# A change to a kernel

A Trainium2 kernel in raw Bass. Each change is traced through the code before it is run; then its result is given, and at the end why.

## The inputs

From the reference program:

~~~python
D_MODEL = 1024
BATCH = 1
SEQ = 512
DEPTH = 2
N_EVEN = (DEPTH + 1) // 2
N_ODD = DEPTH // 2
ALPHA = (2 * DEPTH) ** 0.25
BETA = (8 * DEPTH) ** -0.25
LN_EPS = 1e-5
MLSTM_HEADS = 4
RET_HEADS = 4
HEAD_DIM = D_MODEL // 8
MLSTM_W = MLSTM_HEADS * HEAD_DIM
RET_W = RET_HEADS * HEAD_DIM
CHUNK = 128
CONV_WIDTH = 4
IN0_SPLITS = (MLSTM_W, 2 * MLSTM_W, 3 * MLSTM_W, 4 * MLSTM_W,
              4 * MLSTM_W + MLSTM_HEADS, 4 * MLSTM_W + 2 * MLSTM_HEADS,
              4 * MLSTM_W + 2 * MLSTM_HEADS + RET_W,
              4 * MLSTM_W + 2 * MLSTM_HEADS + 2 * RET_W,
              4 * MLSTM_W + 2 * MLSTM_HEADS + 3 * RET_W)
IN0_COLS = 4 * MLSTM_W + 2 * MLSTM_HEADS + 4 * RET_W
DIL_HEADS = 8
DIL_DH = D_MODEL // 16
DIL_W = DIL_HEADS * DIL_DH
DIL_CONFIGS = ((128, 1), (512, 4), (2048, 16))
IN1_COLS = len(DIL_CONFIGS) * 3 * DIL_W
N_EXPERTS = 32
N_GROUPS = 4
EXPERTS_PER_GROUP = N_EXPERTS // N_GROUPS
TOP_K = 2
D_EXPERT = D_MODEL // 4
MOE_BLOCK = 128
def setup_inputs(seed: int = 0) -> dict:
    key = jax.random.key(seed)
    ks = jax.random.split(key, 18)
    f32 = jnp.float32
    def nrm(k, shape, scale):
        return jax.random.normal(k, shape, f32) * scale
    return {
        "x": nrm(ks[0], (BATCH, SEQ, D_MODEL), 1.0),
        "w_in_even": nrm(ks[1], (N_EVEN, D_MODEL, IN0_COLS), D_MODEL ** -0.5),
        "i_bias": nrm(ks[2], (N_EVEN, MLSTM_HEADS), 0.1),
        "f_bias": jnp.linspace(3.0, 6.0, MLSTM_HEADS)[None] + nrm(ks[3], (N_EVEN, MLSTM_HEADS), 0.1),
        "conv_w": nrm(ks[4], (N_EVEN, CONV_WIDTH, 2 * MLSTM_W), CONV_WIDTH ** -0.5),
        "conv_b": nrm(ks[5], (N_EVEN, 2 * MLSTM_W), 0.02),
        "mlstm_norm_g": 1.0 + nrm(ks[6], (N_EVEN, MLSTM_W), 0.02),
        "ret_norm_g": 1.0 + nrm(ks[7], (N_EVEN, RET_W), 0.02),
        "w_out_even": nrm(ks[8], (N_EVEN, MLSTM_W + RET_W, D_MODEL), (MLSTM_W + RET_W) ** -0.5 * BETA),
        "w_in_odd": nrm(ks[9], (N_ODD, D_MODEL, IN1_COLS), D_MODEL ** -0.5),
        "w_out_odd": nrm(ks[10], (N_ODD, DIL_W, D_MODEL), DIL_W ** -0.5 * BETA),
        "router_w": nrm(ks[11], (D_MODEL, N_EXPERTS), D_MODEL ** -0.5),
        "router_bias": nrm(ks[12], (N_EXPERTS,), 0.01),
        "w_gate": nrm(ks[13], (DEPTH, N_EXPERTS, D_MODEL, D_EXPERT), D_MODEL ** -0.5),
        "w_up": nrm(ks[14], (DEPTH, N_EXPERTS, D_MODEL, D_EXPERT), D_MODEL ** -0.5),
        "w_down": nrm(ks[15], (DEPTH, N_EXPERTS, D_EXPERT, D_MODEL), D_EXPERT ** -0.5 * BETA),
        "ln_g": 1.0 + nrm(ks[16], (DEPTH, 2, D_MODEL), 0.02),
        "ln_b": nrm(ks[17], (DEPTH, 2, D_MODEL), 0.02),
    }
def setup_inputs(seed=0):
    import zlib
    import numpy as np
    out = dict(_drawn_inputs(seed))
    spreads = {}
    factors = {'i_bias': 200.0, 'conv_b': 3.12, 'ret_norm_g': 3.468}
    for name, (base, spread) in spreads.items():
        noise = np.random.default_rng([zlib.crc32(name.encode()), seed]).standard_normal(out[name].shape)
        drawn = base * np.exp(spread * noise) if base else spread * noise
        out[name] = __import__('jax').numpy.asarray(drawn.astype(out[name].dtype))
    for name, factor in factors.items():
        out[name] = (out[name] * factor).astype(out[name].dtype)
    return out
~~~

## The kernel

This version passes the check below. Parts that the changes do not touch are left out, as marked.

~~~python
import concourse.bass as bass
from concourse import mybir
from contextlib import ExitStack, contextmanager
class Count:
    def __init__(self, eng, name="count"):
        self.eng, self.reg = eng, eng.alloc_register(name)
    def wait(self, sem, value, met):
        self.eng.reg_mov(self.reg, value)
        value = self.eng.snap(self.reg)
        self.eng.wait_ge(met, 1)
        self.eng.wait_ge(sem, value)
class Order:
    def __init__(self, eng, sem, count=None):
        self.eng, self.sem, self.n, self.loop = eng, sem, 0, None
        self.count = count or Count(eng)
    def __call__(self, ins, plain=False):
# ... lines 17 to 19 left out
        if plain:
            self.count.wait(self.sem, value, self.sem)
# ... lines 22 to 24 left out
    def rolled(self, i, per_iter, iters):
        start = self.n
        self.loop, self.n = i * per_iter + start, 0
        yield
        assert self.n == per_iter, f"{self.n} links per iteration, not {per_iter}"
        self.loop, self.n = None, start + per_iter * iters
def trunk(nc, x, w_in_even, i_bias, f_bias, conv_w, conv_b, mlstm_norm_g, ret_norm_g, w_out_even,
# ... lines 32 to 35 left out
    ds = bass.ds
    P = 128
    T, D = x.shape[1], x.shape[2]
    NT, KT = T // P, D // P
    HD = D // 8
    NH = 4
    VW = HD + 1
    DH = D // 16
# ... lines 44 to 61 left out
    with ctx:
# ... lines 63 to 67 left out
            def take(self, name, shape, dt):
                n = 1
                for s in shape[1:]:
                    n *= s
                n *= 2 if dt == bf16 else 4
                t = nc.alloc_sbuf_tensor_at(name, shape, dt, offset=self.at)
                self.at += (n + 31) // 32 * 32
                assert self.at <= self.end, name
                return t
        const = Zone(BASE, 18 * KB)
        ident = const.take("ident", [P, P], f32)
        dist = const.take("dist", [P, T], f32)
        mask = const.take("mask", [P, P], f32)
        near = const.take("near", [P, 2, 256], f32)
        before = const.take("before", [P, P], bf16)
# ... lines 83 to 90 left out
        nslope = const.take("nslope", [P, 8], f32)
# ... lines 92 to 101 left out
        one = const.take("one", [P, 1], f32)
# ... lines 103 to 111 left out
        mbd = [z.take(f"mbd{i}", [P, NT, P], f32) for i in range(2)]
        hm = [z.take(f"hm{i}", [P, NT, HD], f32) for i in range(2)]
        z = Zone(XZ, 32 * KB)
# ... lines 115 to 121 stand in the diff
        bv = z.take("bv", [P, 8, 3 * NCOL], f32)
        cmp = z.take("cmp", [1, NBLK, E], f32)
        R = BASE + 66 * KB
# ... lines 125 to 142 left out
        q3 = z.take("q3", [P, 3, 4, T], f32)
        k3 = z.take("k3", [P, 3, 4, T], f32)
        v3 = z.take("v3", [P, 3, NT, 8 * DH], f32)
        ms = z.take("ms", [P, 2, NT, 8], f32)
        dn = z.take("dn", [P, 2, NT, 8], f32)
# ... lines 148 to 152 left out
        mm = [z.take(f"mm{i}", [P, NT], f32) for i in range(2)]
        nm = [z.take(f"nm{i}", [P, NT], f32) for i in range(2)]
# ... lines 155 to 207 left out
        bank = [ctx.enter_context(nc.psum_tensor(f"bank{i}", [P, 512], f32)) for i in range(8)]
        h_rows = [nc.dram_tensor(f"h_rows{i}", [T, D], f32).ap() for i in range(2)]
        y_rows = [nc.dram_tensor(f"y_rows{i}", [2 * T, D], f32).ap() for i in range(2)]
        SR = 8 * DH + 16
        far = nc.dram_tensor("far_rows", [T, SR], f32).ap()
        def sem(name):
            return ctx.enter_context(nc.semaphore(name))
# ... lines 215 to 217 left out
        consts = sem("consts_ready")
# ... lines 219 to 221 left out
        unit_done = sem("unit_done")
        ev_a, ev_d = sem("evacuated_act"), sem("evacuated_dve")
# ... lines 224 to 248 left out
        (xg_tr, xgt_a, xgt_d, gu_done, sg_ready, hh_ready, ht_tr, ht_sb, dn_done, ya_ready,
         yd_ready, idx_ready, moe_done) = (
            [sem(f"{s}{l}") for l in range(2)] for s in
            ("xg_transposed", "xgt_ready_act", "xgt_ready_dve", "gate_up_done", "silu_ready",
             "hidden_ready", "hidden_transposed", "hidden_t_ready", "down_done", "y_ready_act",
# ... lines 254 to 260 stand in the diff
            ("odd_weights_t", "odd_wt_act", "odd_wt_dve", "odd_out", "odd_out_kept"))
        far_out, far_in = sem("far_rows_stored"), sem("far_rows_loaded")
        mx_ready, we_ready, wn_ready, far_scaled, yo_ready = (sem(s) for s in
# ... lines 264 to 270 left out
        def perm(ap):
# ... lines 272 to 274 left out
        def _(sp):
# ... lines 276 to 279 left out
            def load_ln(n):
                if n:
                    sp.wait_ge(ln_out, 4 * n)
                for i, w in enumerate((ln_g, ln_b)):
                    sp.dma_start(lngb[:, i, :], w[n // 2, n % 2:n % 2 + 1, :].to_broadcast([P, D]))\
# ... lines 285 to 289 left out
            def expert_weights(l):
                sp.wait_ge(blk_ready, l + 1)
                iters = sp.value_load(ni[0:1, 1:2], min_val=1, max_val=NBLK // 4)
                with sp.Fori(0, iters) as it:
                    for par in range(2):
                        e = [sp.value_load(be[0:1, ds(4 * it + 2 * par + b, 1)], min_val=0, max_val=E - 1)
                             for b in range(2)]
                        sp.wait_ge(gu_done[l], 2 * it + par + 1)
                        for b in range(2):
                            for i, w in enumerate((w_gate, w_up)):
                                sp.dma_start(
                                    wgu[:, par, b, i, :, :].rearrange("p k f -> p (k f)"),
                                    w[l][ds(e[b], 1)].rearrange("a (p k) f -> p (a k f)", p=P))\
# ... lines 303 to 341 left out
            for hp in range(4):
                sp.wait_ge(oe_ready, 4 * hp + 4 + 2)
                sp.dma_start(farv[:, :, 2 * DH * hp:2 * DH * (hp + 1)],
                             q3[:, 1, hp, :].rearrange("p (a c) -> p a c", a=NT)).then_inc(far_out, 16)
            sp.dma_start(farv[:, :, 8 * DH:8 * DH + 8], ms[:, 1, :, :]).then_inc(far_out, 16)
            sp.dma_start(farv[:, :, 8 * DH + 8:], dn[:, 1, :, :]).then_inc(far_out, 16)
            sp.wait_ge(far_out, 6 * 16)
            fart = far.rearrange("(t p) c -> p t c", p=P)
            sp.dma_start(me[:, :, :], fart[:, :, 8 * DH:]).then_inc(far_in, 16)
            sp.dma_start(q3[:, 2, :, :], fart[:, :, 0:8 * DH]).then_inc(far_in, 16)
# ... lines 352 to 361 left out
        def _(pool):
# ... lines 363 to 408 left out
            for c in (0, P):
                last = pool.affine_select(out=near[:, 1, c:c + P], in_=near[:, 1, c:c + P],
                                          compare_op=ALU.is_ge, fill=BIG, base=0, pattern=[[-4, P]],
                                          channel_multiplier=4)
            last.then_inc(consts, 1)
            pool.wait_ge(cw_sb, 1)
            pool.wait_ge(ev_a, 2 + 2)
            pool.wait_ge(ev_d, 2 + 2)
            qk_m = qk[:, 0, :, :, :].rearrange("p a h t -> p (a h) t")
            pool.wait_ge(consts, 1)
# ... lines 419 to 431 left out
            pool.tensor_tensor(og[:, 1, :, :], og[:, 1, :, :],
                               gn[:, 1:2, :].to_broadcast([P, NT, NH * HD]), ALU.mult).then_inc(og_ready, 1)
            pool.wait_ge(og_ready, 1)
            def head_gain(branch, base):
                with pool.Fori(0, 2) as i:
                    if branch == 0:
                        for par in range(2):
                            hd = 2 * i + par
                            pool.wait_ge(d_ready, 2 * i + (base + par + 1))
                            pool.tensor_tensor(
                                mbd[par][:, :, :],
                                mb[:, ds(hd, 1), :].rearrange("p a (j t) -> p (a j) t", t=P),
                                mask[:, None, :].to_broadcast([P, NT, P]), ALU.add).then_inc(mbd_ready, 1)
                    for par in range(2):
                        hd = 2 * i + par
                        pool.wait_ge(yn_ready, 2 * i + (base + par + 1))
                        dst = og[:, branch, :, ds(hd * HD, HD)]
                        other = dst if branch else gn[:, 0:1, ds(hd * HD, HD)].to_broadcast([P, NT, HD])
                        pool.tensor_tensor(dst, hm[par][:, :, :], other, ALU.mult).then_inc(y_done, 1)
# ... lines 451 to 453 left out
            def ln_shift(n):
                pool.wait_ge(ln_in, 32 * (n + 1))
                for t in range(NT):
                    pool.wait_ge(ln_scaled, 4 * n + t + 1)
                    pool.tensor_tensor(h[:, t, :], h[:, t, :], lngb[:, 1, :], ALU.add).then_inc(ln_out, 1)
            def dispatch(l):
                pool.wait_ge(tb_ready, l + 1)
                pool.wait_ge(h_stored, 16 * NT * (l + 1))
                moved = Order(pool, idx_ready[l], link.count)
# ... lines 463 to 481 left out
                with pool.Fori(0, iters) as it, moved.rolled(it, 4, 0):
                    for par in range(2):
                        col = column(2 * it + (par + 2))
                        link.count.wait(xg_tr[l], 2 * it + (par + 1), consts)
                        moved(pool.tensor_copy(gidx[par][:, :], ti[:, ds(col, 1)]), plain=True)
                        gather(par)
                    for par in range(2):
# ... lines 489 to 491 left out
                        link.count.wait(y_out[l][par], 16 * it + 16, consts)
                        moved(pool.tensor_copy(sidx[par][:, :], td[:, ds(col, 1)]), plain=True)
                        scatter(par, yt[par])
                for par in range(2):
                    link.count.wait(xg_in[l][par], 16 * iters + 16, consts)
                    link.count.wait(y_out[l][par], 16 * iters + 16, consts)
                pool.memset(gidx[0][:, :], 0).then_inc(moe_done[l], 1)
            ln_shift(0)
# ... lines 500 to 507 stand in the diff
                wb = w2[:, :, 2 * hp:2 * hp + 2, None].to_broadcast([P, NT, 2, DH])
                pool.tensor_tensor(o2, o2, wb, ALU.mult).then_inc(far_scaled, 1)
            ln_shift(2)
# ... lines 511 to 513 left out
        def _(act):
            link = Order(act, act_o)
            act.sem_inc(ev_a, 2)
# ... lines 517 to 526 left out
            act.dma_start(gn[:, 0, :], mlstm_norm_g.to_broadcast([P, NH * HD])).then_inc(gn_in, 16)
            act.dma_start(gn[:, 1, :], ret_norm_g.to_broadcast([P, NH * HD])).then_inc(gn_in, 16)
            act.dma_start(rw[:, :, :], router_w.rearrange("(k p) e -> p k e", p=P)).then_inc(rw_in, 16)
            act.dma_start(rb[:, :], router_bias.rearrange("(a e) -> a e", a=1).to_broadcast([P, E]))\
               .then_inc(rw_in, 16)
            def split_xt(base, nk):
                for k in range(nk):
                    act.wait_ge(xt_ps, base + k + 1)
                    act.activation(xt_hi[:, k, :], bank[k][:, :], ACT.Copy).then_inc(xt_h, 1)
            def split_unit(u, slot):
                act.wait_ge(raw_in[slot], u * 8 + (16 - 8 * slot) if not isinstance(u, int)
# ... lines 538 to 547 stand in the diff
            split_xt(0, KT)
            for u in range(2):
                split_unit(u, u)
            act.wait_ge(gate_exp, 1)
            link(act.activation(ex[:, :], zf[:, :], ACT.Exp))
            act.activation(ex[:, :], ex[:, :], ACT.Ln, bias=one[0:4, 0:1]).then_inc(gate_ln, 1)
            with act.Fori(0, 2) as j:
                for i in range(4):
                    st = 4 * (i % 2)
                    split_unit(8 * j + (2 * i + 2), 0)
                    if i < 2:
                        dsts = [(qk[:, ds(j, 1), i, b, :].rearrange("p a t -> p (a t)"), bank[st + b][:, :])
                                for b in range(2)]
                    elif i == 2:
                        dsts = [(v[:, ds(j, 1), b, :, 0:HD].rearrange("p a h e -> p (a h) e"),
                                 bank[st + b][:, :].rearrange("p (h e) -> p h e", e=HD)) for b in range(2)]
                    else:
                        dsts = [(og[:, ds(j, 1), b, :].rearrange("p a t -> p (a t)"), bank[st + b][:, :])
                                for b in range(2)]
                    evacuate(4 * j + i, dsts)
                    split_unit(8 * j + (2 * i + 3), 1)
            act.wait_ge(ev_d, 8 + 2)
            act.wait_ge(ev_a, 8 + 2)
# ... lines 571 to 574 left out
            act.wait_ge(consts, 1)
            act.wait_ge(unit_done, 16 + 2)
            act.wait_ge(silu_done, 1)
            def stage_k(branch, hd, par, n):
                act.wait_ge(s_ready, n + 1)
                act.activation(ks[par][:, :], qk[:, branch, 1, ds(hd, 1), :].rearrange("p a t -> p (a t)"),
                               ACT.Copy, scale=SCALE).then_inc(ks_ready, 1)
            with act.Fori(0, 2) as i:
                for par in range(2):
                    stage_k(1, 2 * i + par, par, 2 * i + par)
                for par in range(2):
                    act.wait_ge(pt_ready, 2 * i + (par + 1))
                    act.activation(dd[par][:, 0:T], dist[:, :], ACT.Exp, scale=lgam[:, ds(2 * i + par, 1)])\
                       .then_inc(d_ready, 1)
            act.wait_ge(mb_ps, 1)
            for i in range(NH):
                ins = act.activation(mb[:, i, :], bank[i][:, :], ACT.Copy)
            ins.then_inc(mb_sb, 1)
            act.wait_ge(uc_sb, 1)
            act.activation(en[:, :, :], uc[:, :, 32:32 + NH], ACT.Exp).then_inc(en_sb, 1)
            act.wait_ge(mb_sb, 1)
            with act.Fori(0, 2) as i:
                for par in range(2):
                    stage_k(0, 2 * i + par, par, 2 * i + (NH + par))
                for par in range(2):
                    hd = 2 * i + par
# ... lines 601 to 615 left out
            def ln_normalise(n):
                act.wait_ge(ln_nmr, n + 1)
                for t in range(NT):
                    act.activation(h[:, t, :], h[:, t, :], ACT.Identity, scale=rstd[:, t:t + 1],
                                   bias=nmr[:, t:t + 1]).then_inc(ln_norm, 1)
            def router(l):
                for t in range(NT):
                    act.wait_ge(rt_ps, NT * l + t + 1)
                    for b in range(2):
                        ins = act.activation(ht[:, 4 * b:4 * b + 4, t * P:(t + 1) * P],
                                             bank[2 * (t % 2) + b][:, :].rearrange("p (k t) -> p k t", t=P),
                                             ACT.Copy)
# ... lines 628 to 631 left out
            def experts(l):
                act.wait_ge(tb_ready, l + 1)
                iters = act.value_load(ni[0:1, 1:2], min_val=1, max_val=NBLK // 4)
                def rows_t(q, par):
                    act.wait_ge(xg_tr[l], q + (par + 1))
                    act.wait_ge(gu_done[l], q + (par + 1))
                    act.activation(xgt[par][:, 0:4, :], bank[0][:, :].rearrange("p (k t) -> p k t", t=P),
                                   ACT.Copy).then_inc(xgt_a[l], 1)
# ... lines 640 to 643 left out
                def hidden_t(q, par):
                    act.wait_ge(ht_tr[l], q + (par + 3))
                    act.wait_ge(dn_done[l], q + (par + 1))
                    act.activation(htt[par][:, :, :], bank[4][:, 0:2 * P].rearrange("p (k t) -> p k t", t=P),
                                   ACT.Copy).then_inc(ht_sb[l], 1)
                def y_gated(q, par, it):
                    act.wait_ge(dn_done[l], q + (par + 3))
                    act.wait_ge(y_out[l][par], 16 * it + 16)
                    act.activation(yt[par][:, 0:512], bank[5][:, :], ACT.Copy,
                                   scale=gt[:, ds(q + par, 1)]).then_inc(ya_ready[l], 1)
                with act.Fori(0, iters) as it:
# ... lines 655 to 664 left out
            router(0)
            experts(0)
            ln_normalise(1)
# ... lines 668 to 713 stand in the diff
            split_xt(24, 4)
            ln_normalise(2)
            router(1)
# ... lines 717 to 719 left out
        def _(dve):
            link = Order(dve, dve_o)
            dve.sem_inc(w_lo, 2)
            dve.sem_inc(ev_d, 2)
            dve.sem_inc(pt_ready, 2)
            dve.sem_inc(o_read, 2)
            dve.sem_inc(oe_ready, 2)
# ... lines 727 to 733 left out
                    dve.tensor_tensor(xt_lo[:, k, :], bank[k][:, :], xt_hi[:, k, :], ALU.subtract)\
                       .then_inc(xt_l, 1)
            def split_unit(u, slot):
# ... lines 737 to 746 stand in the diff
                link(dve.tensor_scalar(s, var, EPS, None, ALU.add))
                link(dve.tensor_scalar(y.bitcast(i32), s.bitcast(i32), -0.5, 1597463007.0, ALU.mult, ALU.add))
                for _ in range(3):
                    link(dve.scalar_tensor_tensor(w, y, -0.5, y, ALU.mult, ALU.mult))
                    link(dve.tensor_tensor(w, w, s, ALU.mult))
                    link(dve.scalar_tensor_tensor(y, w, 1.5, y, ALU.add, ALU.mult))
            dve.wait_ge(consts, 1)
# ... lines 754 to 757 left out
            link(dve.scalar_tensor_tensor(rest, rest, -4.0, quarter, ALU.mult, ALU.add))
            link(dve.scalar_tensor_tensor(near[:, 1, P:2 * P], rest, BIG, near[:, 1, P:2 * P], ALU.mult, ALU.add))
# ... lines 760 to 767 left out
            dve.wait_ge(consts, 1)
# ... lines 769 to 774 left out
            link(dve.tensor_scalar(zf[:, :], bank[7][32:36, :], fbias, None, ALU.add))
            link(dve.tensor_copy(mrow[:, :], zf[:, :]))
            dve.scalar_tensor_tensor(zf[:, :], mrow[:, :], -1.0, mrow[:, :], ALU.mult, ALU.min)\
# ... lines 778 to 781 left out
            link(dve.tensor_tensor_scan(mrow[:, :], ex[:, :], zf[:, :], 0.0, ALU.mult, ALU.add))
            link(dve.scalar_tensor_tensor(rows[0:4, :], bank[7][0:4, :], gb[0:4, 0:1], mrow[:, :],
                                          ALU.add, ALU.subtract))
            link(dve.tensor_copy(zf[:, :], mrow[:, :]))
            link(dve.tensor_tensor_scan(mrow[:, :], rows[0:4, :], rows[0:4, :], 0.0, ALU.max, ALU.max))
            dve.scalar_tensor_tensor(rows[32:36, :], zf[:, :], -1.0, mrow[:, :], ALU.mult, ALU.subtract)\
               .then_inc(rows_ready, 1)
            with dve.Fori(0, 2) as j:
                for i in range(4):
                    st = 4 * (i % 2)
                    split_unit(8 * j + (2 * i + 2), 0)
                    if i < 2:
                        dsts = [(qk[:, ds(j, 1), i, b, :].rearrange("p a t -> p (a t)"), bank[st + b][:, :])
                                for b in (2, 3)]
                    elif i == 2:
                        dsts = [(v[:, ds(j, 1), b, :, 0:HD].rearrange("p a h e -> p (a h) e"),
                                 bank[st + b][:, :].rearrange("p (h e) -> p h e", e=HD)) for b in (2, 3)]
                    else:
                        dsts = [(og[:, ds(j, 1), b, :].rearrange("p a t -> p (a t)"), bank[st + b][:, :])
# ... lines 801 to 805 left out
            def weigh(par, n, dec):
# ... lines 807 to 810 left out
                src = (bank[b][:, :], bank[b + 1][:, 0:384], bank[b + 2][:, 0:256], bank[b + 1][:, 384:512])
# ... lines 812 to 843 left out
            with dve.Fori(0, 2) as i, link.rolled(i, 2 * 5 + 4 + 11 + 2, 2):
                for par in range(2):
                    weigh(par, 2 * i + NH, lambda par, kb, w: dd[par][:, OFF[kb]:OFF[kb] + w])
                for par in range(2):
                    hd = 2 * i + par
# ... lines 849 to 868 left out
            def residual(c, half):
                dve.wait_ge(unit_done, c)
                st = 4 * (half if c < 30 else 1 - half)
# ... lines 872 to 874 left out
                ins.then_inc(ev_d, 1)
                return ins
            def layer_norm(n):
# ... lines 878 to 888 left out
                for t in range(NT):
                    dve.wait_ge(ln_norm, 4 * n + t + 1)
                    dve.tensor_tensor(h[:, t, :], h[:, t, :], lngb[:, 0, :], ALU.mult).then_inc(ln_scaled, 1)
            def route(l):
# ... lines 893 to 926 left out
                dve.tensor_tensor(ohs[:, :, :], oh[:, 0, :, :], oh[:, 1, :, :], ALU.add).then_inc(oh_ready, 1)
# ... lines 928 to 972 left out
            def experts(l):
# ... lines 974 to 980 left out
                def hidden(q, par):
                    dve.wait_ge(sg_ready[l], q + (par + 1))
                    dve.wait_ge(ht_tr[l], q + (par + 1))
                    dve.tensor_tensor(hh[par][:, :], sg[par][:, :], bank[2 + par][:, F:2 * F], ALU.mult)\
                       .then_inc(hh_ready[l], 1)
                def y_gated(q, par, it):
                    dve.wait_ge(dn_done[l], q + (par + 3))
                    dve.wait_ge(y_out[l][par], 16 * it + 16)
                    dve.tensor_scalar(yt[par][:, 512:D], bank[6][:, :], gt[:, ds(q + par, 1)], None, ALU.mult)\
                       .then_inc(yd_ready[l], 1)
                with dve.Fori(0, iters) as it:
# ... lines 992 to 998 left out
            def add_experts(l):
                dve.wait_ge(h_stored, 16 * NT * (l + 1))
                for t in range(NT):
                    dve.wait_ge(y2_in[t % 2], 16 * (2 * l + t // 2 + 1))
                    yy = y2[t % 2]
                    link(dve.scalar_tensor_tensor(h[:, t, :], h[:, t, :], ALPHA, yy[:, 0:D], ALU.mult, ALU.add))
                    dve.tensor_tensor(h[:, t, :], h[:, t, :], yy[:, D:2 * D], ALU.add).then_inc(y2_read, 1)
# ... lines 1006 to 1011 left out
            dve.wait_ge(ev_d, 10 + 2)
            layer_norm(0)
            route(0)
            experts(0)
            add_experts(0)
            layer_norm(1)
# ... lines 1018 to 1071 stand in the diff
            link(dve.tensor_tensor(mx[:, :, :], m1, m2, ALU.max))
            link(dve.tensor_tensor(w1[:, :, :], m1, mx[:, :, :], ALU.subtract))
            dve.tensor_tensor(w2[:, :, :], m2, mx[:, :, :], ALU.subtract).then_inc(mx_ready, 1)
            dve.wait_ge(we_ready, 1)
            link(dve.tensor_tensor(dsum[:, :, :], w1[:, :, :], d1, ALU.mult))
            link(dve.tensor_tensor(mx[:, :, :], w2[:, :, :], d2, ALU.mult))
            link(dve.tensor_tensor(dsum[:, :, :], dsum[:, :, :], mx[:, :, :], ALU.add))
            link(dve.reciprocal(dsum[:, :, :], dsum[:, :, :]))
            link(dve.tensor_tensor(w1[:, :, :], w1[:, :, :], dsum[:, :, :], ALU.mult))
            dve.tensor_tensor(w2[:, :, :], w2[:, :, :], dsum[:, :, :], ALU.mult).then_inc(wn_ready, 1)
            def near_out(hp):
                return q3[:, 0, hp, :].rearrange("p (t u c) -> p t u c", t=NT, u=2)
            for hp in range(4):
                ins = dve.tensor_tensor(near_out(hp), near_out(hp),
                                        w1[:, :, 2 * hp:2 * hp + 2, None].to_broadcast([P, NT, 2, DH]), ALU.mult)
            link(ins)
            for hp in range(4):
                dve.wait_ge(far_scaled, hp + 1)
                o2 = q3[:, 2, :, 2 * DH * hp:2 * DH * (hp + 1)].rearrange("p t (u c) -> p t u c", u=2)
                dve.tensor_tensor(near_out(hp), near_out(hp), o2, ALU.add).then_inc(yo_ready, 1)
# ... lines 1092 to 1094 left out
            dve.wait_ge(ev_d, 21 + 2)
# ... lines 1096 to 1101 left out
        def _(pe):
# ... lines 1103 to 1105 left out
            pe.sem_inc(s2_ready, 2)
            pe.sem_inc(o2_ready, 2)
# ... lines 1108 to 1111 left out
            def transpose_tiles(nk, src):
                for k in range(nk):
                    for t in range(NT):
                        ins = pe.transpose(bank[k][:, t * P:(t + 1) * P], src(k, t), ident[:, :])
# ... lines 1116 to 1133 left out
            def chunk(c, a, u, st, x_cols=None):
                pe.wait_ge(ev_d, c + 1)
                if a is not None:
                    pe.wait_ge(ev_a, a + 1)
                for half in range(2):
                    unit(u + half, half, half, lambda i: bank[st + i][:, :], x_cols)
            pe.wait_ge(consts, 1)
# ... lines 1141 to 1165 left out
            pe.wait_ge(ev_a, 8 + 2)
            pe.wait_ge(ev_d, 8 + 2)
# ... lines 1168 to 1171 left out
            def scores(branch, hd, par, n):
# ... lines 1173 to 1175 left out
                dst = (bank[b][:, :], bank[b + 1][:, 0:384], bank[b + 2][:, 0:256], bank[b + 1][:, 384:512])
# ... lines 1177 to 1244 left out
            def experts(l):
# ... lines 1246 to 1265 left out
                def down(q, par, it):
                    pe.wait_ge(hh_ready[l], q + (par + 3))
                    for k in range(2):
                        ins = pe.transpose(bank[4][:, k * P:(k + 1) * P], hh[par][:, k:F:2], ident[:, :])
# ... lines 1270 to 1281 left out
                with pe.Fori(0, iters) as it:
# ... lines 1283 to 1297 left out
            with pe.Fori(1, 3) as g:
                for i in range(2):
                    chunk(2 * g + (10 + i), 2 * g + (8 + i), 4 * g + (U_ODD + 2 * i), 4 * i)
            for g in range(3):
# ... lines 1302 to 1361 stand in the diff
                    ins = pe.transpose(bank[hp][:, t * P:(t + 1) * P], q3[:, 0, hp, t * P:(t + 1) * P], ident[:, :])
                ins.then_inc(xt_ps, 1)
            pe.wait_ge(xt_l, 3 * KT + 4)
# ... lines 1365 to 1385 left out
~~~

## The check

Each version is built for the chip and then run in the instruction-level simulator with its race detector on. The run must end, and the outputs must be finite and agree with the reference within bounds. A version can fail by a data race, a semaphore race, a deadlock, NaN or inf, wrong values, a read of memory that it has not written, or a refusal by the build. The simulator fills memory that was never written with NaN and refuses most reads of bytes that still belong to an earlier tile.

## Change 1, to the kernel above

~~~diff
--- before.py
+++ after.py
@@ -115,7 +115,7 @@
         qz = [z.take(f"qz{i}", [P, 3, T], f32) for i in range(2)]
         sc = [z.take(f"sc{i}", [P, NT, 256], f32) for i in range(2)]
         ptt = [z.take(f"ptt{i}", [P, NT, 256], f32) for i in range(2)]
-        bh = z.take("bh", [P, 2, 256], f32)
+        bh = [z.take(f"bh{i}", [P, 2, 256], f32) for i in range(2)]
         z = Zone(XZ, 32 * KB)
         ht = z.take("ht", [P, KT, T], f32)
         aoh = z.take("aoh", [P, 8, P], f32)
@@ -254,7 +254,7 @@
              "y_ready_dve", "pool_indices", "moe_done"))
         y2_in = [sem("y2_in0"), sem("y2_in1")]
         y2_read = sem("y2_read")
-        qz_zero, bh_ready, qz_ready = sem("qz_zeroed"), sem("bias_ready"), sem("q_staged")
+        bh_ready, qz_ready = sem("bias_ready"), sem("q_staged")
         s2_ready, sb_ready, nm_ready, p_ready = (sem(s) for s in
             ("odd_scores", "odd_biased", "odd_neg_max", "odd_weights"))
         t_ready, pta, ptd, o2_ready, oe_ready = (sem(s) for s in
@@ -500,8 +500,30 @@
             dispatch(0)
             ln_shift(1)
             pool.wait_ge(unit_done, U_WOUT2 + 2)
-            pool.memset(qz[0][64:P, :, :], 0.0)
-            pool.memset(qz[1][0:64, :, :], 0.0).then_inc(qz_zero, 1)
+            link(pool.memset(qz[0][64:P, :, :], 0.0))
+            link(pool.memset(qz[1][0:64, :, :], 0.0))
+            pool.wait_ge(ev_d, 19 + 2)
+            pool.wait_ge(ev_a, 17 + 2)
+            def stage_q(hp, par):
+                rr = slice(64 * par, 64 * par + 64)
+                ins = pool.tensor_copy(qz[par][rr, :, :], q3[rr, :, ds(hp, 1), :].rearrange("p g a t -> p (g a) t"))
+                ins.then_inc(qz_ready, 1)
+                if isinstance(hp, int):
+                    pool.wait_ge(qz_ready, 2 * hp + par + 1)
+                else:
+                    link.count.wait(qz_ready, 2 * hp + (par + 1), consts)
+                pool.tensor_tensor(bh[par][:, :, :], near[:, :, :],
+                                   nslope[:, None, ds(2 * hp + par, 1)].to_broadcast([P, 2, 256]), ALU.mult)\
+                    .then_inc(bh_ready, 1)
+            stage_q(0, 0)
+            pool.wait_ge(bh_ready, 1)
+            stage_q(0, 1)
+            with pool.Fori(1, 4) as hp:
+                for par in range(2):
+                    pool.wait_ge(sb_ready, 4 * hp + (2 * par - 2))
+                    pool.wait_ge(bh_ready, 2 * hp + par)
+                    link.count.wait(s2_ready, 4 * hp + 2 * par, consts)
+                    stage_q(hp, par)
             pool.wait_ge(wn_ready, 1)
             for hp in range(4):
                 o2 = q3[:, 2, :, 2 * DH * hp:2 * DH * (hp + 1)].rearrange("p t (u c) -> p t u c", u=2)
@@ -538,10 +560,10 @@
                             else 16 * (u // 2 + 1))
                 act.wait_ge(unit_done, u + 1)
                 act.activation(wh[slot][:, :, :], raw[slot][:, :, :], ACT.Copy).then_inc(w_hi, 1)
-            def evacuate(c, dsts):
+            def evacuate(c, dsts, scale=1.0):
                 act.wait_ge(unit_done, 2 * c + 4)
-                for n, (dst, src) in enumerate(dsts):
-                    ins = act.activation(dst, src, ACT.Copy)
+                for dst, src in dsts:
+                    ins = act.activation(dst, src, ACT.Copy, scale=scale)
                 ins.then_inc(ev_a, 1)
             act.wait_ge(gate_in, 16)
             act.activation(wif_hi[:, :, :], wif[:, :, :], ACT.Copy).then_inc(gate_hi, 1)
@@ -668,46 +690,50 @@
             split_xt(16, KT)
             for u in range(2):
                 split_unit(U_ODD + u, u)
-            def odd_evac(c, st, dst, src_of):
-                evacuate(c, [(dst(b), src_of(bank[st + b][:, :])) for b in range(2)])
+            def odd_evac(c, st, dst, src_of, scale=1.0):
+                evacuate(c, [(dst(b), src_of(bank[st + b][:, :])) for b in range(2)], scale)
+            def q_scale(i):
+                return 1.0 if i else DH ** -0.5
             for i, t in enumerate((q3, k3)):
                 split_unit(U_ODD + 2 * i + 2, 0)
-                odd_evac(10 + i, 4 * i, lambda b: t[:, 0, b, :], lambda s: s)
+                odd_evac(10 + i, 4 * i, lambda b: t[:, 0, b, :], lambda s: s, q_scale(i))
                 split_unit(U_ODD + 2 * i + 3, 1)
             with act.Fori(1, 3) as g:
                 for i, t in enumerate((q3, k3)):
                     split_unit(4 * g + (U_ODD + 2 * i + 2), 0)
                     odd_evac(2 * g + (10 + i), 4 * i,
                              lambda b: t[:, ds(g, 1), b, :].rearrange("p g (a j) -> p (g a) j", a=4),
-                             perm)
+                             perm, q_scale(i))
                     split_unit(4 * g + (U_ODD + 2 * i + 3), 1)
             for g in range(3):
                 split_unit(U_ODDV + 2 * g + 2, 0)
                 odd_evac(16 + g, 4 * (g % 2), lambda b: v3[:, g, b, :], lambda s: s)
                 split_unit(U_ODDV + 2 * g + 3, 1)
-            act.wait_ge(qz_zero, 1)
-            act.wait_ge(ev_d, 19 + 2)
-            act.wait_ge(ev_a, 17 + 2)
-            with act.Fori(0, 4) as hp:
-                for par in range(2):
-                    rr = slice(64 * par, 64 * par + 64)
-                    act.wait_ge(s2_ready, 4 * hp + (2 * par + 1))
-                    act.activation(qz[par][rr, :, :], q3[rr, :, ds(hp, 1), :].rearrange("p g a t -> p (g a) t"),
-                                   ACT.Copy, scale=DH ** -0.5).then_inc(qz_ready, 1)
-                for b in range(4):
-                    par, lay = b // 2, b % 2
-                    act.wait_ge(nm_ready, 4 * hp + (b + 1))
-                    for t in range(NT):
-                        cols = slice(P, 256) if (lay == 0 and t == 0) else slice(0, 256)
-                        ins = act.activation(sc[lay][:, t, cols], sc[lay][:, t, cols], ACT.Exp,
-                                             bias=nm[lay][:, t:t + 1],
-                                             accum_out=dn[:, lay, t, ds(2 * hp + par, 1)])
-                    ins.then_inc(p_ready, 1)
-                    act.wait_ge(t_ready, 4 * hp + (b + 1))
-                    act.wait_ge(o2_ready, 4 * hp + (b + 1))
-                    lo = P if lay == 0 else 0
-                    act.activation(ptt[lay][:, 0:2, :].rearrange("p a c -> p (a c)")[:, lo:512],
-                                   bank[4][:, lo:512], ACT.Copy).then_inc(pta, 1)
+            def exps(hp, k):
+                lay = k % 2
+                act.wait_ge(nm_ready, 4 * hp + (k + 1))
+                for t in range(NT):
+                    cols = slice(P, 256) if (lay == 0 and t == 0) else slice(0, 256)
+                    ins = act.activation(sc[lay][:, t, cols], sc[lay][:, t, cols], ACT.Exp,
+                                         bias=nm[lay][:, t:t + 1],
+                                         accum_out=dn[:, lay, t, ds(2 * hp + k // 2, 1)])
+                ins.then_inc(p_ready, 1)
+            def keep_weights(hp, k):
+                lay = k % 2
+                act.wait_ge(t_ready, 4 * hp + (k + 1))
+                act.wait_ge(o2_ready, 4 * hp + (k + 1))
+                lo = P if lay == 0 else 0
+                act.activation(ptt[lay][:, 0:2, :].rearrange("p a c -> p (a c)")[:, lo:512],
+                               bank[4][:, lo:512], ACT.Copy).then_inc(pta, 1)
+            def pair_steps(hp, last):
+                for k in range(4):
+                    if not (last and k == 3):
+                        exps(hp, k + 1)
+                    keep_weights(hp, k)
+            exps(0, 0)
+            with act.Fori(0, 3) as hp:
+                pair_steps(hp, False)
+            pair_steps(3, True)
             act.wait_ge(mx_ready, 1)
             link(act.activation(w1[:, :, :], w1[:, :, :], ACT.Exp))
             act.activation(w2[:, :, :], w2[:, :, :], ACT.Exp).then_inc(we_ready, 1)
@@ -737,10 +763,11 @@
                 dve.wait_ge(w_hi, u + 1)
                 dve.tensor_tensor(wl[slot][:, :, :], raw[slot][:, :, :], wh[slot][:, :, :], ALU.subtract)\
                    .then_inc(w_lo, 1)
-            def evacuate(c, dsts):
+            def evacuate(c, dsts, scale=None):
                 dve.wait_ge(unit_done, 2 * c + 4)
                 for dst, src in dsts:
-                    ins = dve.tensor_copy(dst, src)
+                    ins = (dve.tensor_scalar(dst, src, scale, None, ALU.mult) if scale
+                           else dve.tensor_copy(dst, src))
                 ins.then_inc(ev_d, 1)
             def rsqrt(var, n):
                 y, w, s = rstd[:, 0:n], nwt[:, 0:n], nmr[:, 0:n]
@@ -1018,54 +1045,68 @@
             split_xt(16, KT)
             for u in range(2):
                 split_unit(U_ODD + u, u)
-            def odd_evac(c, st, dst, src_of):
-                evacuate(c, [(dst(b), src_of(bank[st + b][:, :])) for b in (2, 3)])
+            def odd_evac(c, st, dst, src_of, scale=None):
+                evacuate(c, [(dst(b), src_of(bank[st + b][:, :])) for b in (2, 3)], scale)
+            def q_scale(i):
+                return None if i else DH ** -0.5
             for i, t in enumerate((q3, k3)):
                 split_unit(U_ODD + 2 * i + 2, 0)
-                odd_evac(10 + i, 4 * i, lambda b: t[:, 0, b, :], lambda s: s)
+                odd_evac(10 + i, 4 * i, lambda b: t[:, 0, b, :], lambda s: s, q_scale(i))
                 split_unit(U_ODD + 2 * i + 3, 1)
             with dve.Fori(1, 3) as g:
                 for i, t in enumerate((q3, k3)):
                     split_unit(4 * g + (U_ODD + 2 * i + 2), 0)
                     odd_evac(2 * g + (10 + i), 4 * i,
                              lambda b: t[:, ds(g, 1), b, :].rearrange("p g (a j) -> p (g a) j", a=4),
-                             perm)
+                             perm, q_scale(i))
                     split_unit(4 * g + (U_ODD + 2 * i + 3), 1)
             for g in range(3):
                 split_unit(U_ODDV + 2 * g + 2, 0)
                 odd_evac(16 + g, 4 * (g % 2), lambda b: v3[:, g, b, :], lambda s: s)
                 split_unit(U_ODDV + 2 * g + 3, 1)
             dve.wait_ge(unit_done, U_WOUT2 + 2)
-            with dve.Fori(0, 4) as hp, link.rolled(hp, 4, 4):
-                for b in range(4):
-                    par, lay = b // 2, b % 2
-                    hd = 2 * hp + par
-                    n = 4 * hp + b
-                    link.count.wait(s2_ready, n + 3, consts)
-                    if lay == 0:
-                        dve.tensor_scalar(bh[:, :, :], near[:, :, :], nslope[:, ds(hd, 1)], None, ALU.mult)\
-                           .then_inc(bh_ready, 1)
-                    if lay == 0:
-                        link.count.wait(bh_ready, 2 * hp + (par + 1), consts)
-                    for t in range(NT):
-                        c = slice(P, 256) if (lay == 0 and t == 0) else slice(0, 256)
-                        bk = bank[2 * lay + t // 2][:, 256 * (t % 2):256 * (t % 2) + 256]
-                        ins = dve.tensor_tensor_reduce(out=sc[lay][:, t, c], in0=bk[:, c], in1=bh[:, lay, c],
-                                                       scale=1.0, scalar=-3.0e38, op0=ALU.add, op1=ALU.max,
-                                                       accum_out=mm[lay][:, t:t + 1])
-                    link(ins)
-                    dve.tensor_copy(ms[:, lay, :, ds(hd, 1)].rearrange("p t a -> p (t a)"), mm[lay][:, :])\
-                       .then_inc(sb_ready, 1)
-                    dve.tensor_scalar(nm[lay][:, :], mm[lay][:, :], -1.0, None, ALU.mult).then_inc(nm_ready, 1)
-                    dve.wait_ge(t_ready, n + 1)
-                    dve.wait_ge(o2_ready, n + 1)
-                    dve.tensor_copy(ptt[lay][:, 2:4, :].rearrange("p a c -> p (a c)"), bank[5][:, :])\
-                       .then_inc(ptd, 1)
-                    dve.wait_ge(o2_ready, n + 3)
-                    dve.wait_ge(qz_ready, 2 * hp + 2)
-                    dve.tensor_copy(
-                        q3[:, lay, ds(hp, 1), :].rearrange("p g (t u c) -> p (g t) u c", t=NT, u=2)[:, :, par, :],
-                        bank[6 + lay][:, 0:NT * DH].rearrange("p (t c) -> p t c", c=DH)).then_inc(oe_ready, 1)
+            def biased(hp, k):
+                lay, hd = k % 2, 2 * hp + k // 2
+                if lay == 0:
+                    dve.wait_ge(bh_ready, hd + 1)
+                if isinstance(hp, int):
+                    dve.wait_ge(s2_ready, 4 * hp + k + 3)
+                else:
+                    link.count.wait(s2_ready, 4 * hp + (k + 3), consts)
+                for t in range(NT):
+                    c = slice(P, 256) if (lay == 0 and t == 0) else slice(0, 256)
+                    bk = bank[2 * lay + t // 2][:, 256 * (t % 2):256 * (t % 2) + 256]
+                    ins = dve.tensor_tensor_reduce(out=sc[lay][:, t, c], in0=bk[:, c], in1=bh[k // 2 % 2][:, lay, c],
+                                                   scale=1.0, scalar=-3.0e38, op0=ALU.add, op1=ALU.max,
+                                                   accum_out=mm[lay][:, t:t + 1])
+                link(ins)
+                dve.tensor_scalar(nm[lay][:, :], mm[lay][:, :], -1.0, None, ALU.mult).then_inc(nm_ready, 1)
+                dve.tensor_copy(ms[:, lay, :, ds(hd, 1)].rearrange("p t a -> p (t a)"), mm[lay][:, :])\
+                   .then_inc(sb_ready, 1)
+            def keep_weights(hp, k):
+                dve.wait_ge(t_ready, 4 * hp + (k + 1))
+                dve.wait_ge(o2_ready, 4 * hp + (k + 1))
+                dve.tensor_copy(ptt[k % 2][:, 2:4, :].rearrange("p a c -> p (a c)"), bank[5][:, :])\
+                   .then_inc(ptd, 1)
+            def keep_out(hp, k):
+                par, lay = k // 2, k % 2
+                dve.wait_ge(o2_ready, 4 * hp + (k + 3))
+                dve.wait_ge(qz_ready, 2 * hp + 2)
+                dve.tensor_copy(
+                    q3[:, lay, ds(hp, 1), :].rearrange("p g (t u c) -> p (g t) u c", t=NT, u=2)[:, :, par, :],
+                    bank[6 + lay][:, 0:NT * DH].rearrange("p (t c) -> p t c", c=DH)).then_inc(oe_ready, 1)
+            def pair_steps(hp, last):
+                for k in range(4):
+                    if not (last and k == 3):
+                        biased(hp, k + 1)
+                    keep_weights(hp, k)
+                    if k:
+                        keep_out(hp, k - 1)
+                keep_out(hp, 3)
+            biased(0, 0)
+            with dve.Fori(0, 3) as hp, link.rolled(hp, 4, 3):
+                pair_steps(hp, False)
+            pair_steps(3, True)
             dve.wait_ge(far_in, 32)
             m1, d1, m2, d2 = ms[:, 0, :, :], dn[:, 0, :, :], me[:, :, 0:8], me[:, :, 8:16]
             dve.wait_ge(p_ready, 16)
@@ -1302,60 +1343,63 @@
                 chunk(16 + g, 14 + g, U_ODDV + 2 * g, 4 * (g % 2), by_residue if g else in_order)
             pe.wait_ge(ev_a, 17 + 2)
             pe.wait_ge(ev_d, 19 + 2)
-            with pe.Fori(0, 4) as hp:
-                def pair_tile(a, g, cols):
-                    return a[:, g, ds(hp, 1), cols].rearrange("p a t -> p (a t)")
-                def odd_scores(b):
-                    par, lay = b // 2, b % 2
-                    pe.wait_ge(qz_ready, 2 * hp + (par + 1))
-                    for t in range(NT):
-                        blk = slice(t * P, (t + 1) * P)
-                        bk = bank[2 * lay + t // 2][:, 256 * (t % 2):256 * (t % 2) + 256]
-                        if lay == 0 and t == 0:
-                            ins = pe.matmul(bk[:, P:256], qz[par][:, 0, blk], pair_tile(k3, 0, blk),
-                                            start=True, stop=True)
-                        elif lay == 0:
-                            ins = pe.matmul(bk, qz[par][:, 0, blk], pair_tile(k3, 0, slice((t - 1) * P, (t + 1) * P)),
-                                            start=True, stop=True)
-                        else:
-                            for g in (1, 2):
-                                ins = pe.matmul(bk[:, (g - 1) * P:g * P], qz[par][:, g, blk],
-                                                pair_tile(k3, g, blk), start=True, stop=True)
-                    ins.then_inc(s2_ready, 1)
-                def weights_t(b):
-                    lay = b % 2
-                    pe.wait_ge(p_ready, 4 * hp + (b + 1))
-                    for t in range(NT):
-                        for c in range(2):
-                            if lay == 0 and t == 0 and c == 0:
-                                continue
-                            ins = pe.transpose(bank[4 + t // 2][:, 256 * (t % 2) + c * P:256 * (t % 2) + (c + 1) * P],
-                                               sc[lay][:, t, c * P:(c + 1) * P], ident[:, :])
-                    ins.then_inc(t_ready, 1)
-                def odd_mix(b):
-                    par, lay = b // 2, b % 2
-                    pe.wait_ge(pta, 4 * hp + (b + 1))
-                    pe.wait_ge(ptd, 4 * hp + (b + 1))
-                    pe.wait_ge(oe_ready, 4 * hp + (b + 1))
-                    hv = lambda g, t: v3[:, g, t, ds((2 * hp + par) * DH, DH)]
-                    for t in range(NT):
-                        o = bank[6 + lay][:, t * DH:(t + 1) * DH]
-                        w = lambda c: ptt[lay][:, t, c * P:(c + 1) * P]
-                        if lay == 0 and t == 0:
-                            ins = pe.matmul(o, w(1), hv(0, 0), start=True, stop=True)
-                        else:
-                            g = (0, 0) if lay == 0 else (1, 2)
-                            s = (t - 1, t) if lay == 0 else (t, t)
-                            pe.matmul(o, w(0), hv(g[0], s[0]), start=True, stop=False)
-                            ins = pe.matmul(o, w(1), hv(g[1], s[1]), start=False, stop=True)
-                    ins.then_inc(o2_ready, 1)
-                odd_scores(0)
-                odd_scores(1)
-                for b in range(4):
-                    weights_t(b)
-                    if b < 2:
-                        odd_scores(b + 2)
-                    odd_mix(b)
+            def pair_tile(hp, g, cols):
+                return k3[:, g, ds(hp, 1), cols].rearrange("p a t -> p (a t)")
+            def odd_scores(hp, k):
+                par, lay, pair = k // 2 % 2, k % 2, hp + k // 4
+                pe.wait_ge(qz_ready, 2 * hp + (k // 2 + 1))
+                for t in range(NT):
+                    blk = slice(t * P, (t + 1) * P)
+                    bk = bank[2 * lay + t // 2][:, 256 * (t % 2):256 * (t % 2) + 256]
+                    if lay == 0 and t == 0:
+                        ins = pe.matmul(bk[:, P:256], qz[par][:, 0, blk], pair_tile(pair, 0, blk),
+                                        start=True, stop=True)
+                    elif lay == 0:
+                        ins = pe.matmul(bk, qz[par][:, 0, blk], pair_tile(pair, 0, slice((t - 1) * P, (t + 1) * P)),
+                                        start=True, stop=True)
+                    else:
+                        for g in (1, 2):
+                            ins = pe.matmul(bk[:, (g - 1) * P:g * P], qz[par][:, g, blk],
+                                            pair_tile(pair, g, blk), start=True, stop=True)
+                ins.then_inc(s2_ready, 1)
+            def weights_t(hp, k):
+                lay = k % 2
+                pe.wait_ge(p_ready, 4 * hp + (k + 1))
+                for t in range(NT):
+                    for c in range(2):
+                        if lay == 0 and t == 0 and c == 0:
+                            continue
+                        ins = pe.transpose(bank[4 + t // 2][:, 256 * (t % 2) + c * P:256 * (t % 2) + (c + 1) * P],
+                                           sc[lay][:, t, c * P:(c + 1) * P], ident[:, :])
+                ins.then_inc(t_ready, 1)
+            def odd_mix(hp, k):
+                par, lay = k // 2, k % 2
+                pe.wait_ge(pta, 4 * hp + (k + 1))
+                pe.wait_ge(ptd, 4 * hp + (k + 1))
+                pe.wait_ge(oe_ready, 4 * hp + (k + 1))
+                hv = lambda g, t: v3[:, g, t, ds((2 * hp + par) * DH, DH)]
+                for t in range(NT):
+                    o = bank[6 + lay][:, t * DH:(t + 1) * DH]
+                    w = lambda c: ptt[lay][:, t, c * P:(c + 1) * P]
+                    if lay == 0 and t == 0:
+                        ins = pe.matmul(o, w(1), hv(0, 0), start=True, stop=True)
+                    else:
+                        g = (0, 0) if lay == 0 else (1, 2)
+                        s = (t - 1, t) if lay == 0 else (t, t)
+                        pe.matmul(o, w(0), hv(g[0], s[0]), start=True, stop=False)
+                        ins = pe.matmul(o, w(1), hv(g[1], s[1]), start=False, stop=True)
+                ins.then_inc(o2_ready, 1)
+            def pair_steps(hp, last):
+                for k in range(4):
+                    weights_t(hp, k)
+                    if not (last and k >= 2):
+                        odd_scores(hp, k + 2)
+                    odd_mix(hp, k)
+            odd_scores(0, 0)
+            odd_scores(0, 1)
+            with pe.Fori(0, 3) as hp:
+                pair_steps(hp, False)
+            pair_steps(3, True)
             for hp in range(4):
                 pe.wait_ge(yo_ready, hp + 1)
                 for t in range(NT):
~~~

### Trace

1. Hunks in diff order.
   - `bh` becomes two tiles of [P, 2, 256] f32 in the 32 KB zone that also holds `qz`, `sc` and `ptt`.
   - Semaphore `qz_zero` is dropped.
   - Pool links its two `qz` memsets, then stages q into `qz[par]` and computes `bh[par]`, guarded by `sb_ready`, `bh_ready` and `s2_ready`.
   - ACT `evacuate` takes a scale, its odd q evacuation uses `DH ** -0.5`, its q staging goes, and exps run one step ahead of `keep_weights`.
   - DVE `evacuate` takes a scale, and its loop becomes `biased`, `keep_weights`, `keep_out`, with biased one step ahead. `nm` is now written before the `ms` copy.
   - PE scores run two steps ahead across pairs, over banks 0-7.

2. Space. `qz` takes 2 x 3 x 512 x 4 = 12288 bytes, `sc` 2 x 4096 = 8192, `ptt` 8192 and `bh` 2 x 2048 = 4096. The sum is 32768. The next lines open `Zone(XZ, 32 * KB)`. The opening line of the first zone is left out of sight if it is not the printed one just above the hunk, which also reads `z = Zone(XZ, 32 * KB)`. Against that size the allocation is exactly full, and `assert self.at <= self.end` admits equality.

3. Do the new 2048 bytes overlap live data? Pool writes `bh[1]` after `pool.wait_ge(unit_done, U_WOUT2 + 2)` and `ev_d` 21, so earlier projection readers and DVE's layer 0 routing are behind it. Later users of the zone follow DVE's last `biased`, through `far_in`, `yo_ready` and `xt_ps`. Nothing printed collides.

4. Scale. Old staging multiplied q by `DH ** -0.5`, which is 64 ** -0.5 = 0.125. The new evacuations scale only i = 0 (`q3`) on both engines, in group 0 and groups 1-2, and `stage_q` uses a plain copy. Each q value is scaled once, exactly. The ACT default 1.0 and DVE default None leave the other evacuations alone. DVE `tensor_scalar` reads PSUM and writes f32 SBUF, which is legal.

5. Pool operands. `q3[rr, :, ds(hp, 1), :]` gives [64, 3, 512], matching `qz[par][rr]`. `nslope[:, None, ds(...)]` is [P, 1, 1], broadcast to [P, 2, 256]. All operands are SBUF, so the Trainium skill's PSUM rule for GpSimd holds. Does Pool see DVE's writes to `near`? They precede DVE's `ev_d` increments, and Pool waits `ev_d` 21. The `nslope` writer is left out; ACT or DVE work before those evacuations would be covered, since `ev_a` 19 is waited too. The same waits cover `q3`.

6. Pool against Pool. The skill's GPSIMD page says consecutive Pool instructions do not order the cores. The memsets pass through `link`. In `stage_q` the copy is waited by `qz_ready`, 2*hp+par+1. Before the next stage, `bh_ready` is waited at 1, then 2*hp+par: 2, 3, ..., 7. Increments of both semaphores are therefore serial and have one producer.

7. Reuse of `qz` and `bh`. `s2_ready` starts at 2, so score n makes it n+3. At hp = 1, par = 0, Pool waits `s2_ready` 4, meaning scores 0 and 1, the readers of old `qz[0]`, are done; `sb_ready` 2 means biased 0 and 1 have read `bh[0]`. At par = 1 the values are 6 and 4: scores 2, 3 and biased 2, 3. At hp = 3, par = 1 they are 14 and 12: scores and biased through 11, the users of pair 2 par 1. The increment `sb_ready` sits on the `ms` copy, after the reductions. Any initial increment of `sb_ready` would be in left-out lines; none is printed.

8. PE readers. `odd_scores(hp, k)` waits `qz_ready` 2*hp + k//2 + 1. For hp = 0, k = 0..5 this is 1, 1, 2, 2, 3, 3. For k = 4 the pair is hp + 1, `par` is 0, and stage (1, 0) is the third increment. Count of scores: 2 + 3*4 + 2 = 16.

9. Banks 0-3 and `sc`. Can score n+2 overwrite a bank DVE still reads for n? PE order is weights_t(n), score n+2, mix(n). `weights_t(n)` waits `p_ready` n+1, after exps n, after `nm_ready` n+1, after the linked reductions. Meanwhile biased n+1 uses the other bank pair. Biased n+2 overwrites `sc[lay]` and `nm[lay]` only after `s2_ready` n+5, hence after weights_t(n); matmuls complete in program order by the skill's TensorE page.

10. Banks 4-5 and `ptt`. `weights_t(n+1)` follows mix(n), which waits `pta` and `ptd` n+1, so both readers have finished. `keep_weights(n)` waits `o2_ready` n+1; with initial 2 this is mix n-2, the former reader of `ptt[lay]`.

11. Banks 6-7. Mix n waits `oe_ready` n+1, with initial 2 meaning `keep_out` n-2 is done. `keep_out(n)` waits `o2_ready` n+3, mix n itself. It overwrites `q3[:, lay, hp]`; `qz_ready` 2*hp+2 says both stages of that pair have read it, and Pool's early staging reads only pair hp+1.

12. Deadlock at a pair boundary. DVE in trip 0 ends biased 4, keep 3, out 2, out 3. Biased 4 needs `bh_ready` 3 (Pool, after biased 1 and score 1) and `s2_ready` 7 (score 4, issued after weights_t(2)). Out 3 needs mix 3. PE reaches it after weights_t(3) and score 5, which needs `qz_ready` 3; mix 3 needs `pta` 4, `ptd` 4 and `oe_ready` 4. ACT gives `pta` 4 after exps 4, fed by biased 4, already issued. `oe_ready` 4 is out 1. No cycle. At the start, mix 0 needs keep 0, behind biased 1 and exps 1, and score 1 precedes the loop. At the end, k = 3 skips biased and exps, and scores stop at 15.

13. Counts. Biased: 1 + 12 + 3 = 16; exps the same, so `p_ready` 16 is reached. `link.rolled(hp, 4, 3)` sees one link per biased, four per trip; the first link falls in `start`. `hd` for k = 4 is 2*hp+2, and `k // 2 % 2` picks `bh[0]`. `dn` column 2*hp + k//2 agrees.

14. The `ms` order swap. Does `p_ready` 16 still guard the last `ms` copy? Not alone, since `nm` now precedes it. The read of `m1` also waits `far_in` 32, which follows SP's `oe_ready` 18, set by `keep_out` 15, after every `ms` copy on DVE's strict FIFO. The DMA of `ms[:, 1]` has the same guard. So the swap is safe through that path.

15. Removed ACT waits. `qz_zero`, `ev_d` 21 and `ev_a` 19 guarded staging; Pool now holds the latter two, and `qz_ready` follows the linked memsets. ACT's first new write follows `nm_ready` 1, hence score 0, hence PE's own `ev_a` and `ev_d` waits. No printed waiter on `qz_zero` remains.

16. Weighing. No fault was found. The riskiest access is Pool's refill of `qz[par]` and `bh[par]` while scores and biased run ahead; it is closed by `pool.wait_ge(sb_ready, 4 * hp + (2 * par - 2))` and `link.count.wait(s2_ready, 4 * hp + 2 * par, consts)`. Residual doubt lies in the exactly full zone and the unseen `nslope` writer. The forecast is a pass.

Verdict before the run: it passes the check (chance of passing: 88 in 100).

### Result

The version passed the check.

## Why change 1 passed

A near version failed with a data race:

~~~text
RaceCondition: Serialization hazard (Pool instruction with Q7 core 0 writing SBUF partitions 64-79 then Pool instruction with Q7 core 4 writing SBUF partitions 64-79): the earlier instruction is Pool instruction #223 and engine Pool is only synchronized with Pool instructions through #222 when the current instruction issues; two Q7 cores both reading, or both writing, the same 16 SBUF partitions at the same time can corrupt data and hang the Pool engine (seen on trn2 hardware). Make the Pool engine wait for the earlier instruction's completion before it issues the current one.
Earlier instruction:
[cut]
~~~

From that version to this one:

~~~diff
--- before.py
+++ after.py
@@ -501,6 +501,6 @@
             ln_shift(1)
             pool.wait_ge(unit_done, U_WOUT2 + 2)
-            pool.memset(qz[0][64:P, :, :], 0.0)
-            pool.memset(qz[1][0:64, :, :], 0.0)
+            link(pool.memset(qz[0][64:P, :, :], 0.0))
+            link(pool.memset(qz[1][0:64, :, :], 0.0))
             pool.wait_ge(ev_d, 19 + 2)
             pool.wait_ge(ev_a, 17 + 2)
@@ -509,12 +509,18 @@
                 ins = pool.tensor_copy(qz[par][rr, :, :], q3[rr, :, ds(hp, 1), :].rearrange("p g a t -> p (g a) t"))
                 ins.then_inc(qz_ready, 1)
+                if isinstance(hp, int):
+                    pool.wait_ge(qz_ready, 2 * hp + par + 1)
+                else:
+                    link.count.wait(qz_ready, 2 * hp + (par + 1), consts)
                 pool.tensor_tensor(bh[par][:, :, :], near[:, :, :],
                                    nslope[:, None, ds(2 * hp + par, 1)].to_broadcast([P, 2, 256]), ALU.mult)\
                     .then_inc(bh_ready, 1)
-            for par in range(2):
-                stage_q(0, par)
+            stage_q(0, 0)
+            pool.wait_ge(bh_ready, 1)
+            stage_q(0, 1)
             with pool.Fori(1, 4) as hp:
                 for par in range(2):
                     pool.wait_ge(sb_ready, 4 * hp + (2 * par - 2))
+                    pool.wait_ge(bh_ready, 2 * hp + par)
                     link.count.wait(s2_ready, 4 * hp + 2 * par, consts)
                     stage_q(hp, par)
~~~

The easiest break was on Pool. The settled rule counts Q7 cores from the operand's start partition: `qz[0][64:P, :, :]` puts core 0 on partitions 64-79, while the full-height `bh[par]` product puts core 4 there. The GPSIMD page says consecutive Pool instructions are no barrier between cores; the message adds that two cores writing the same 16 partitions are a hazard.

The near version issued the memsets bare, with no Pool completion wait before `bh`. Its message names core 0 then core 4 writing partitions 64-79, with Pool synchronized only through #222. The pair is not named by line. Likely it is the memset of `qz[0]` and the first `bh` product; the copy into `qz[1]` followed by its `bh` product has the same shape.

The passing version links both memsets, waits `qz_ready` between each copy and its product, and waits `bh_ready` before the next copy: 1, then `2 * hp + par` = 2 to 7. The reverse order, core 4 then core 0, is thereby closed too. After the last product, `wn_ready` follows DVE's waits on `bh_ready` up to 8. The inside of `link` is partly unprinted.

On a chip. No chip run of this version is shown, and a pass in the simulator leaves that open.

The trace in hindsight. The forecast was right. Step 6 decided it: it saw that the Pool cores are unordered and found all three guards, with `bh_ready` at 1, then 2 to 7, which recounts correctly. It did not say that a start at partition 64 moves core 0 onto 64-79, and step 16 ranked the `qz` and `bh` refill against PE and DVE as riskier. One clause of step 1 is false: the scores write only banks 0-3, as `bank[2 * lay + t // 2]` shows, while banks 4-7 hold the transposed weights and the mixes, which steps 9 to 11 have right. Step 6 rested on the partly left-out body of `link`, and step 5 on the unseen `nslope` writer. The result settles for the simulator the full zone (12288 + 8192 + 8192 + 4096 = 32768 bytes) and the `nslope` doubt.

To carry over. When work moved to Pool mixes operands starting at partition 64 with full-height ones, map Q7 cores from each start partition and check for a completion wait between neighbours that put different cores on the same 16 partitions, even where the tiles differ.
